# A change to a kernel

A Trainium2 kernel in Tile. Each change is traced through the code before it is run; then its result is given, and at the end why.

## The inputs

From the reference program:

~~~python
D_MODEL = 1024
BATCH = 1
SEQ = 512
DEPTH = 1
CHUNK = 64
QBLK = 128
A_QBLK = CHUNK
HEAD_DIM = 64
A_HEADS = 8
A_DIM = A_HEADS * HEAD_DIM
IDX_HEADS = 8
IDX_DIM = 64
TOPK_MAX = 256
B_HEADS = 8
B_DIM = B_HEADS * HEAD_DIM
C_HEADS = 4
C_HEAD_DIM = 128
C_DIM = C_HEADS * C_HEAD_DIM
N_MEM = 256
N_BRANCH = 3
D_FF = ((8 * D_MODEL // 3 + 255) // 256) * 256
REL_BUCKETS = 32
REL_MAX_DIST = 128
EPS = 1e-6
SPLIT_SIZES = (A_DIM, A_DIM, A_DIM, IDX_HEADS * IDX_DIM, IDX_DIM, IDX_HEADS,
               B_DIM, B_DIM, B_DIM, C_DIM, N_BRANCH * D_MODEL)
N_IN = sum(SPLIT_SIZES)
DEPTH_2 = 2
N_A = DEPTH_2 // 2
N_B = DEPTH_2 - N_A
PLE_DIM = 256
ROPE_THETA = 10000.0
A_HEADS_2 = 4
A_DQK = 128
A_DV = 256
A_QK = A_HEADS_2 * A_DQK
A_VW = A_HEADS_2 * A_DV
A_CONV = 4
A_CHUNK = 64
A_COLS = 2 * A_QK + 3 * A_VW + 2 * A_HEADS_2
B_KV_HEADS = 4
B_HD = 128
DILATED_GROUPS = ((128, 1), (512, 4), (2048, 16))
B_GROUPS = len(DILATED_GROUPS)
B_QW = B_GROUPS * B_KV_HEADS * B_HD
def setup_inputs(seed=0):
    out = dict(first_inputs(seed))
    for name, value in second_inputs(seed + 1).items():
        if name != "x":
            out[name + "_2"] = value
    return out
def setup_inputs(seed=0):
    import zlib
    import numpy as np
    out = dict(_drawn_inputs(seed))
    spreads = {}
    factors = {'b_gate': 8.0,
     'g_mem': 8.0,
     'g_mix_post': 3.319,
     'g_ffn_pre': 3.147,
     'g_ffn_post': 4.719,
     'hnorm_a_2': 3.598,
     'norm_kv_2': 8.0,
     'knorm_2': 8.0,
     'norm_b_2': 8.0,
     'qnorm_b_2': 8.0,
     'ple_norm_2': 7.307}
    for name, (base, spread) in spreads.items():
        noise = np.random.default_rng([zlib.crc32(name.encode()), seed]).standard_normal(out[name].shape)
        drawn = base * np.exp(spread * noise) if base else spread * noise
        out[name] = __import__('jax').numpy.asarray(drawn.astype(out[name].dtype))
    for name, factor in factors.items():
        out[name] = (out[name] * factor).astype(out[name].dtype)
    return out
~~~

## The kernel

This version passes the check below. Parts that the changes do not touch are left out, as marked.

~~~python
import math
from contextlib import ExitStack
import numpy as np
import concourse.bass as bass
import concourse.tile as tile
from concourse import mybir
from concourse import bass_isa
F32 = mybir.dt.float32
F32R = mybir.dt.float32r
BF = mybir.dt.bfloat16
AF = mybir.ActivationFunctionType
OP = mybir.AluOpType
PSUM = bass.MemoryType.PSUM
RMAX = bass_isa.ReduceOp.max
T = 512
# ... lines 16 to 63 left out
class K:
# ... lines 65 to 74 left out
    def mark(s, name):
        pass
# ... lines 77 to 91 left out
    def mm(s, out, l, r, start=False, stop=False):
        s.nc.tensor.matmul(out, l, r, start=start, stop=stop, skip_group_check=True)
    def mm3(s, out, l, r, start=False, stop=False):
        s.mm(out, l[0], r[0], start=start)
        s.mm(out, l[0], r[1])
        s.mm(out, l[1], r[0], stop=stop)
# ... lines 98 to 123 left out
    def w(s, *spec):
        if spec not in s.ready:
            s.pre(*spec)
        return s.ready.pop(spec)
    def blk(s, u, b, m=128):
        return (u[0][:, b * m:(b + 1) * m], u[1][:, b * m:(b + 1) * m])
    def fm_g(s, spec, xs, evac, n=T, m=128):
        u = s.w(*spec)
        ps = s.dps.tile([128, T], F32, name="dps")
        for k in range(8):
            s.mm3(ps[:m, :n], s.blk(u, k, m), (xs[0][:, k, :n], xs[1][:, k, :n]), k == 0, k == 7)
            if k == 3:
                yield
        evac(ps)
        yield
    def fm(s, *args, **kw):
        for _ in s.fm_g(*args, **kw):
            pass
    def fm4_g(s, wname, c0s, xs, evac, nk=8, mid=None, banks=None):
        with ExitStack() as c:
            if banks:
                pt = banks()
                pss = [pt[:, T * i:T * i + T] for i in range(4)]
            else:
                pp = s.pool("fm4", 4, PSUM, ctx=c)
                pss = [pp.tile([128, T], F32, name="fm4") for _ in range(4)]
            g = mid() if mid else iter(())
            for kk in range(nk // 2):
                u = s.w("fm4", wname, tuple(c0s), kk)
                for k2 in range(2):
                    k = 2 * kk + k2
                    for m in range(4):
                        s.mm3(pss[m], s.blk(u, 4 * k2 + m), (xs[0][:, k], xs[1][:, k]), k == 0, k == nk - 1)
                    if k >= 3:
                        next(g, None)
                    yield
            s.drain(g)
            for m in range(4):
                evac(m, pss[m])
# ... lines 163 to 165 left out
    def with_mid(g, mid):
        h = mid()
        for n, _ in enumerate(g):
            if n >= 3:
                next(h, None)
            yield
    @staticmethod
    def weave(main, fill):
        for n in main:
            for _ in range(n):
                next(fill, None)
    @staticmethod
    def drain(g):
        for _ in g:
# ... lines 180 to 192 left out
    def ssq(s, src, n=T):
        nc = s.nc
        with ExitStack() as c:
# ... lines 196 to 204 left out
            S = s.tmp.tile([128, T], F32, name="t512")[:, :n]
# ... lines 206 to 209 left out
    def rstd_g(s, S, n, D, bcp=None, cols=True):
        nc = s.nc
        nt = n // 128
        ps = s.aps.tile([128, T], F32, name="aps")
        bc = (bcp or s.bcp).tile([128, T], F32, name="bc")
        if not cols:
            s.mm(ps[:, :n], s.cst("ones"), S, True, True)
            s.act(bc[:, :n], ps[:, :n], AF.Ln, scale=1.0 / D, bias=s.epsc)
            s.act(bc[:, :n], bc[:, :n], AF.Exp, scale=-0.5)
            yield
            return bc, None
        for t in range(nt):
            s.mm(ps[:, t:t + 1], S[:, 128 * t:128 * t + 128], s.cst("ones")[:, 0:1], True, True)
# ... lines 223 to 231 left out
        nc.vector.tensor_copy(bc[:, :n], ps2[:, :n])
        return bc, cl
    def rstd_from(s, *args, **kw):
        g = s.rstd_g(*args, **kw)
        try:
            while True:
                next(g)
# ... lines 239 to 254 left out
    def setup(s):
# ... lines 256 to 265 left out
        s.bcp = s.pool("bc", 2)
        s.dps = s.pool("dps", 3, PSUM)
# ... lines 268 to 270 left out
        s.xs = (xsp.tile([128, 8, T], F32R, name="xh"), xsp.tile([128, 8, T], F32R, name="xl"))
        s.h = hp.tile([128, 8, T], F32, name="h")
        s.vecs = s.const.tile([128, NV], F32, name="vecs")
        s.csts = s.const.tile([128, NCST], F32, name="csts")
        s.mhalf = s.const.tile([128, 4], F32, name="mhalf")
        nc.gpsimd.memset(s.mhalf, -0.5)
        s.epsc = s.const.tile([128, 1], F32, name="epsc")
        nc.gpsimd.memset(s.epsc, EPS)
        s.identb = s.const.tile([128, 128], BF, name="identb")
        s.sticknegb = s.const.tile([128, 128], BF, name="sticknegb")
        s.chunknegb = s.const.tile([128, 128], BF, name="chunknegb")
    def mixers(s):
        nc, A = s.nc, s.A
        with ExitStack() as ph:
            s.gp = s.pool("gates", 1, ctx=ph)
            s.yp = s.pool("y", 1, ctx=ph)
            s.y32 = s.pool("y32", 2, ctx=ph)
            nc.sync.dma_start(s.vecs, A["vec"])
            x = s.h
            iq = [1536 + 128 * m for m in range(4)]
            nc.sync.dma_start(x[:, 0, :], A["x"][:, 0, :])
            s.pre("fm4", "w_in", tuple(iq), 0)
            for k in range(1, 8):
                nc.sync.dma_start(x[:, k, :], A["x"][:, k, :])
            nc.sync.dma_start(s.csts, A["cst"])
            nc.vector.tensor_copy(s.identb, s.cst("ident"))
            nc.vector.tensor_copy(s.sticknegb, s.cst("stickneg"))
            nc.vector.tensor_copy(s.chunknegb, s.cst("chunkneg"))
            s.xsplit(x, "g_mix_pre")
            s.merged = s.h
            with ExitStack() as ia:
                s.idxp = s.pool("idx", 1, ctx=ia)
                s.dsa_mem(x, iq)
                with ExitStack() as br:
                    s.stick_branch(br)
                s.dsa_topk()
                with ExitStack() as br:
                    s.dsa_branch(br)
            if s.dbg: s.dbg("merged", s.merged)
            s.mark("wout")
            for k in range(8):
                s.split(s.xs[0][:, k], s.xs[1][:, k], s.merged[:, k])
            for k in range(8):
                nc.sync.dma_start(s.h[:, k, :], A["x"][:, k, :])
            r = s.gp.tile([128, 8, T], F32, name="G")
            S = [None]
            s.fm4("w_out", [128 * m for m in range(4)], s.xs, lambda m, ps: s.post_ev(r, S, m, ps))
            for m in range(4, 8):
                s.fm(("fm", "w_out", 128 * m, 128), s.xs, lambda ps: s.post_ev(r, S, m, ps))
            s.ple_proj(0, lambda: s.post_norm(r, S, "g_mix_post"))
        if s.dbg: s.dbg("x1", s.h)
    def post_ev(s, r, S, m, ps, prev=None):
        nc = s.nc
        if prev is None:
            nc.scalar.activation(r[:, m], ps, AF.Copy)
        else:
            nc.vector.tensor_tensor(r[:, m], ps, prev, op=OP.add)
        if S[0] is None:
            S[0] = s.bcp.tile([128, T], F32, name="bc")
            nc.scalar.activation(S[0], r[:, m], AF.Square)
        else:
            t = s.tmp.tile([128, T], F32, name="t512")
            nc.scalar.activation(t, r[:, m], AF.Square)
            nc.vector.tensor_tensor(S[0], S[0], t, op=OP.add)
    def post_norm(s, r, S, g):
        nc = s.nc
        s.mark("postnorm")
        bc, _ = s.rstd_from(S[0], T, 1024, cols=False)
        for k in range(8):
            t = s.tmp.tile([128, T], F32, name="t512")
            nc.vector.scalar_tensor_tensor(t, r[:, k], s.vec(g, k), bc, op0=OP.mult, op1=OP.mult)
            nc.gpsimd.tensor_tensor(s.h[:, k], s.h[:, k], t, op=OP.add)
    def gates_g(s, b, G):
        nc = s.nc
        for m in range(8):
            yield from s.fm_g(("fm", "w_in", 4168 + 1024 * b + 128 * m, 128), s.xs,
                              lambda ps: nc.vector.tensor_tensor(G[:, m], ps, s.bc, op=OP.mult))
    def gates_sigmoid(s, b, G):
        s.table(SIGM)
        for m in range(8):
            s.act(G[:, m], G[:, m], AF.Sigmoid, bias=s.vec("b_gate", 8 * b + m))
        s.table(EXPLN)
# ... lines 353 to 365 stand in the diff
                    t = s.tmp.tile([128, T], F32, name="t512")
                    nc.vector.tensor_tensor(t, ps, G[:, m], op=OP.mult)
                    nc.gpsimd.tensor_tensor(s.merged[:, m], s.merged[:, m], t, op=OP.add)
    def ynew(s):
        return (s.yp.tile([128, 4, T], F32R, name="yh"), s.yp.tile([128, 4, T], F32R, name="yl"))
    def tokmajor_g(s, xs, wspecs, evac, ntt=4):
        with ExitStack() as c:
            pp = s.pool("vps", ntt, PSUM, ctx=c)
            pss = [pp.tile([128, T], F32, name="vps") for _ in range(ntt)]
            for kk in range(4):
                u = s.w(*wspecs, kk)
                for k2 in range(2):
                    k = 2 * kk + k2
                    w = (u[0][:, 512 * k2:512 * k2 + 512], u[1][:, 512 * k2:512 * k2 + 512])
                    for t in range(ntt):
                        x = (xs[0][:, k, 128 * t:128 * t + 128], xs[1][:, k, 128 * t:128 * t + 128])
                        s.mm3(pss[t], x, w, k == 0, k == 7)
                    yield
            for t in range(ntt):
                evac(t, pss[t])
    def stack(s, S, src):
        nc = s.nc
        for hh in range(2):
            r, o = slice(64 * hh, 64 * hh + 64), slice(64 - 64 * hh, 128 - 64 * hh)
            nc.scalar.activation(S[hh][r], src[r], AF.Copy)
            nc.vector.tensor_tensor(S[hh][o], src[r], S[hh][r].bitcast(F32), op=OP.subtract)
    def dup(s, DH, DL, src):
        nc = s.nc
        for hh in range(2):
            r, o = slice(64 * hh, 64 * hh + 64), slice(64 - 64 * hh, 128 - 64 * hh)
            nc.scalar.activation(DH[r, hh], src[r], AF.Copy)
            nc.vector.tensor_copy(DH[o, hh], DH[r, hh].bitcast(F32))
            nc.vector.tensor_tensor(DL[r, hh], src[r], DH[r, hh].bitcast(F32), op=OP.subtract)
            nc.vector.tensor_copy(DL[o, hh], DL[r, hh].bitcast(F32))
    def dsa_mem(s, x, iqc):
        nc, A = s.nc, s.A
        ip = s.idxp
        s.mark("index")
        s.pool_share = 0.5
        s.score = [None] + [ip.tile([128, 128 * (t + 1)], F32, name="score%d" % t) for t in (1, 2, 3)]
        s.maskb = [s.chunknegb] + [ip.tile([128, 128 * (t + 1)], BF, name="mask%d" % t) for t in (1, 2, 3)]
        with ExitStack() as br:
            mp = s.pool("mem", 1, ctx=br)
            mkT = mp.tile([128, 4, 256], F32, name="mkT")
            mv = mp.tile([128, 2, T], F32, name="mv")
            cq = mp.tile([128, 4, T], F32, name="cq")
            mstat = {}
            with ExitStack() as c:
                wk = s.pool("iw", 2, ctx=c)
                one = s.pool("iw1", 1, ctx=c)
                iqs = [one.tile([128, T], F32R, name="iqs%d" % h) for h in range(8)]
                def ev(m, ps):
                    q = wk.tile([128, T], F32, name="q")
                    nc.vector.tensor_tensor(q, ps, s.bc, op=OP.mult)
                    s.stack(iqs[2 * m:2 * m + 2], q)
                def mid():
                    s.bc, s.cols = yield from s.rstd_g(S, T, 1024)
                S = s.ssq(x)
                s.fm4("w_in", iqc, s.xs, ev, mid=mid)
                ikh = one.tile([128, T], F32R, name="ikh")
                ikl = one.tile([128, T], F32R, name="ikl")
                iw = one.tile([128, 32], F32, name="iw")
                iwT = one.tile([8, T], F32, name="iwT")
                def ev(ps):
                    k32 = wk.tile([128, T], F32, name="q")
                    nc.vector.tensor_tensor(k32[0:64], ps[0:64], s.bc[0:64], op=OP.mult)
                    nc.vector.tensor_tensor(k32[64:128], ps[0:64], s.bc[0:64], op=OP.mult)
                    s.split(ikh, ikl, k32)
                    nc.vector.scalar_tensor_tensor(iwT, ps[64:72], 8 ** -0.5, s.bc[64:72], op0=OP.mult, op1=OP.mult)
                s.fm(("fm", "w_in", 2048, 72), s.xs, ev, m=72)
                mh, ml = s.ynew()
                mh = mh.rearrange("p a (b n) -> p (a b) n", b=2)
                ml = ml.rearrange("p a (b n) -> p (a b) n", b=2)
                mem = s.gp.tile([128, 8, T], F32, name="G")[:, :, :256]
# ... lines 440 to 445 stand in the diff
                        nc.scalar.activation(mv[:, t], ps, AF.Copy, scale=mstat["c"][:, t:t + 1])
                    def mid():
                        mstat["b"], mstat["c"] = yield from s.rstd_g(Sm, 256, 1024, bcp=mp)
                    yield from s.with_mid(s.tokmajor_g((mh, ml), ("tm", "w_mem_kv", 512), ev, 2), mid)
                    for h in range(4):
# ... lines 451 to 459 stand in the diff
                        nc.tensor.transpose(pt[:, 8 * t:8 * t + 8], iwT[:, 128 * t:128 * t + 128],
                                            s.cst("ident")[0:8, 0:8])
                    nc.vector.tensor_copy(iw, pt[:, :32])
                    for h in range(8):
                        for t in (3, 2, 1):
                            n = 128 * (t + 1)
                            sp = sps.tile([128, T], F32, name="sps")
                            l = iqs[h][:, 128 * t:128 * t + 128]
                            s.mm(sp[:, :n], l, ikh[:, :n], start=True)
                            s.mm(sp[:, :n], l, ikl[:, :n], stop=True)
                            r = wk.tile([128, T], F32, name="r")
                            nc.scalar.activation(r[:, :n], sp[:, :n], AF.Relu, scale=0.125)
                            w = iw[:, 8 * t + h:8 * t + h + 1]
                            if h == 0:
                                nc.vector.tensor_scalar(s.score[t], r[:, :n], w, None, op0=OP.mult)
# ... lines 475 to 481 stand in the diff
                next(fill)
                s.weave(score_g(), fill)
                s.drain(fill)
                if s.dbg: s.dbg("score3", s.score[3])
            s.mark("mem")
            yh, yl = s.ynew()
            G = s.gp.tile([128, 8, T], F32, name="G")
            with ExitStack() as c:
                wk = s.pool("memw", 2, ctx=c)
                zps = s.pool("zps", 2, PSUM, ctx=c)
                ops = s.pool("ops", 2, PSUM, ctx=c)
                sc = 128 ** -0.5
                st = {}
                def logits(h):
                    z = wk.tile([128, 2, T], F32, name="z")
                    for m in range(2):
                        zp = zps.tile([128, T], F32, name="zps")
                        s.mm(zp, mkT[:, h, 128 * m:128 * m + 128], cq[:, h], True, True)
                        nc.scalar.activation(z[:, m], zp, AF.Copy)
                    mx = wk.tile([128, T], F32, name="mx")
                    nc.vector.tensor_tensor(mx, z[:, 0], z[:, 1], op=OP.max)
                    mb = wk.tile([128, T], F32, name="mb")
                    nc.gpsimd.partition_all_reduce(mb, mx, 128, RMAX)
                    for m in range(2):
                        nc.vector.tensor_tensor(z[:, m], z[:, m], mb, op=OP.subtract)
                    s.act(z, z, AF.Exp, scale=sc)
                    es = wk.tile([128, T], F32, name="es")
                    nc.gpsimd.tensor_tensor(es, z[:, 0], z[:, 1], op=OP.add)
                    st[h] = z, es
                def values(h):
                    e, es = st.pop(h)
                    op = ops.tile([128, T], F32, name="ops")
                    for m in range(2):
                        s.mm(op, mv[:, m, 128 * h:128 * h + 128], e[:, m], m == 0, m == 1)
                    dp = ops.tile([128, T], F32, name="ops")
                    s.mm(dp, s.cst("ones"), es, True, True)
                    rd = s.tmp.tile([128, T], F32, name="t512")
                    s.act(rd, dp, AF.Ln)
                    s.act(rd, rd, AF.Exp, scale=-1.0)
                    y = s.y32.tile([128, T], F32, name="y32")
                    nc.vector.tensor_tensor(y, op, rd, op=OP.mult)
                    if s.dbg: s.dbg("attC%d" % h, y)
                    s.split(yh[:, h], yl[:, h], y)
# ... lines 525 to 536 stand in the diff
    def dsa_topk(s):
        nc = s.nc
        for t in (1, 2, 3):
            n = 128 * (t + 1)
            w = s.score[t]
            nc.gpsimd.memset(w[0:64, n - 64:n], LOWEST)
            for it in range(16):
                m8 = s.small.tile([128, 8], F32, name="m8")
                nc.vector.max(m8, w)
                nc.vector.match_replace(w, m8, w, SENT)
            nc.vector.tensor_scalar(s.maskb[t], w, SENT, NEG, op0=OP.not_equal, op1=OP.mult)
    def stick_branch(s, br):
        nc = s.nc
        s.mark("stick")
        s.pool_share, s.hi_dve = 0.5, True
        vp = s.pool("bv", 1, ctx=br)
        v = vp.tile([128, 4, T], F32, name="v")
        keep = vp.tile([128, 1280], BF, name="keep")
        nc.gpsimd.memset(keep, 1.0)
        for c in (0, 256, 384, 768):
            nc.gpsimd.memset(keep[:, c:c + 1], 0.0)
# ... lines 558 to 572 stand in the diff
            KH = pr.tile([128, 2, T], F32R, name="KH")
            KL = pr.tile([128, 2, T], F32R, name="KL")
            pairs[j] = QS, KH, KL
            def evq(ps):
                q = s.tmp.tile([128, T], F32, name="t512")
                nc.vector.scalar_tensor_tensor(q, ps, 0.125, s.bc, op0=OP.mult, op1=OP.mult)
                s.stack(QS, q)
            def evk(ps):
                k = s.tmp.tile([128, T], F32, name="t512")
                nc.vector.tensor_tensor(k, ps, s.bc, op=OP.mult)
                s.dup(KH, KL, k)
            yield from s.fm_g(("fm", "w_in", 2120 + 128 * j, 128), s.xs, evq)
            yield from s.fm_g(("fm", "w_in", 2632 + 128 * j, 128), s.xs, evk)
        def logits(h):
            j, hh = divmod(h, 2)
            QS, KH, KL = pairs[j]
            zt = zpp.tile([128, 3 * T], F32, name="z")
            z = zt[:, :1280]
            for t in (3, 2, 0, 1):
                n = 128 * (t + 1)
                o = zt[:, QOFF[t]:QOFF[t] + n]
                q = QS[hh][:, 128 * t:128 * t + 128]
                s.mm(o, q, KH[:, hh, :n], start=t != 0)
                s.mm(o, q, KL[:, hh, :n])
                s.mm(o[:, n - 128:], s.sticknegb, s.identb, stop=True)
            e = wk.tile([128, 1280], F32, name="e")
            nc.scalar.activation(e, z, AF.Abs)
            s.act(e, e, AF.Exp, scale=-1.0)
            s.act(e, e, AF.Ln, bias=1.0)
            nc.vector.scalar_tensor_tensor(e, z, 0.0, e, op0=OP.max, op1=OP.add)
            c = wk.tile([128, 1280], F32, name="c")
            nc.vector.tensor_tensor_scan(c[:, ::-1], keep, e[:, ::-1], 0.0, op0=OP.mult, op1=OP.add)
            nc.vector.tensor_tensor(c, z, c, op=OP.subtract)
            s.act(c, c, AF.Exp)
            st[h] = c
        def transp(h):
            a = st[h]
            aT = w1.tile([128, 1280], F32, name="aT")
            for lo, n, ii, pool in ((0, 512, (0,), s.aps), (512, 512, (1, 3), s.dps), (1024, 256, (2,), s.dps)):
                ps = pool.tile([128, T], F32, name=("aps" if pool is s.aps else "dps"))
                for i in ii:
                    for t in range(i, 4):
                        c = TOFF[i] - lo + 128 * (t - i)
                        nc.tensor.transpose(ps[:, c:c + 128], a[:, QOFF[t] + 128 * i:QOFF[t] + 128 * i + 128],
                                            s.cst("ident"))
                nc.scalar.activation(aT[:, lo:lo + n], ps[:, :n], AF.Copy)
            st[h] = aT
        def values(h):
            j, hh = divmod(h, 2)
            a = st.pop(h)
            o = ops.tile([128, T], F32, name="o")
            for i in range(4):
                s.mm(o[:, 128 * i:], v[:, i, 128 * j:128 * j + 128], a[:, TOFF[i]:TOFF[i] + TW[i]], i == 0, i == 3)
            if hh == 0:
                ys[j] = s.y32.tile([128, T], F32, name="y32")
            r = slice(64 * hh, 64 * hh + 64)
            nc.scalar.activation(ys[j][r], o[r], AF.Copy)
            if hh:
                if s.dbg: s.dbg("attB%d" % j, ys[j])
                s.split(yh[:, j], yl[:, j], ys[j])
        def main():
            for h in range(8):
                logits(h)
                yield 2
                if h:
                    transp(h - 1)
# ... lines 639 to 646 stand in the diff
        def fill():
# ... lines 648 to 660 stand in the diff
    def dsa_branch(s, br):
        nc, A = s.nc, s.A
        s.mark("dsa")
        s.pool_share, s.hi_dve = 0.5, False
        vp = s.pool("av", 1, ctx=br)
        v = vp.tile([128, 4, 4, 192], F32, name="v")
        nc.gpsimd.memset(v[:, :, :, 64:128], 1.0)
        def ev(t, ps):
            p4 = ps.rearrange("p (a b c) -> p a b c", a=4, b=2)
            for b in range(2):
                nc.scalar.activation(v[:, t, :, 128 * b:128 * b + 64], p4[:, :, b, :], AF.Copy,
# ... lines 672 to 686 stand in the diff
            QH = pr.tile([128, 2, T], F32R, name="QH")
            QL = pr.tile([128, 2, T], F32R, name="QL")
            pairs[j] = KS, QH, QL
            def evq(ps):
                q = s.tmp.tile([128, T], F32, name="t512")
                nc.vector.tensor_tensor(q, ps, s.bc, op=OP.mult)
                s.dup(QH, QL, q)
            def evk(ps):
                k = s.tmp.tile([128, T], F32, name="t512")
                nc.vector.tensor_tensor(k, ps, s.bc, op=OP.mult)
                s.stack(KS, k)
            yield from s.fm_g(("fm", "w_in", 128 * j, 128), s.xs, evq)
            yield from s.fm_g(("fm", "w_in", 512 + 128 * j, 128), s.xs, evk)
        def logits(h):
            j, hh = divmod(h, 2)
            KS, QH, QL = pairs[j]
            strip = wk.tile([128, T], F32, name="strip")
            nc.sync.dma_start(strip, A["relb"][h])
            zt = zpp.tile([128, 3 * T], F32, name="z")
            for i in (0, 1, 3, 2):
                zi = zt[:, TOFF[i]:TOFF[i] + TW[i]]
                k = KS[hh][:, 128 * i:128 * i + 128]
                s.mm(zi, k, QH[:, hh, 128 * i:], start=i != 3)
                s.mm(zi, k, QL[:, hh, 128 * i:])
                for t in range(i, 4):
                    s.mm(zi[:, 128 * (t - i):128 * (t - i) + 128],
                         s.maskb[t][:, 128 * i:128 * i + 128] if t else s.chunknegb, s.identb, stop=t == 3)
            l = wk.tile([128, 1280], F32, name="l")
            for i in range(4):
                sl = slice(TOFF[i], TOFF[i] + TW[i])
                nc.vector.scalar_tensor_tensor(l[:, sl], zt[:, sl], 0.125, strip[:, :TW[i]],
                                               op0=OP.mult, op1=OP.add)
            mx = w1.tile([128, T], F32, name="mx")
            nc.vector.tensor_copy(mx[:, :128], l[:, :128])
            nc.vector.tensor_tensor(mx[:, 128:], l[:, 128:512], l[:, 512:896], op=OP.max)
            nc.vector.tensor_tensor(mx[:, 256:], mx[:, 256:], l[:, 1024:1280], op=OP.max)
            nc.vector.tensor_tensor(mx[:, 384:], mx[:, 384:], l[:, 896:1024], op=OP.max)
            mb = wk.tile([128, T], F32, name="mb")
            nc.gpsimd.partition_all_reduce(mb, mx, 128, RMAX)
            for i in range(4):
                sl = slice(TOFF[i], TOFF[i] + TW[i])
                nc.vector.tensor_tensor(l[:, sl], l[:, sl], mb[:, 128 * i:], op=OP.subtract)
            s.act(l, l, AF.Exp)
            st[h] = l
        def values(h):
            j, hh = divmod(h, 2)
            a = st.pop(h)
            o = ops.tile([128, T], F32, name="o")
            for i in range(4):
                s.mm(o[:, 128 * i:], v[:, i, j, 64 * hh:64 * hh + 128], a[:, TOFF[i]:TOFF[i] + TW[i]],
                     i == 0, i == 3)
            if hh == 0:
                ys[j] = s.y32.tile([128, T], F32, name="y32")
            r, d = slice(64 * hh, 64 * hh + 64), slice(64 - 64 * hh, 128 - 64 * hh)
            rd = s.tmp.tile([128, T], F32, name="t512")
            s.act(rd[r], o[d], AF.Ln)
            s.act(rd[r], rd[r], AF.Exp, scale=-1.0)
            nc.vector.tensor_tensor(ys[j][r], o[r], rd[r], op=OP.mult)
            if hh:
                if s.dbg: s.dbg("attA%d" % j, ys[j])
                s.split(yh[:, j], yl[:, j], ys[j])
        def main():
            for h in range(8):
                logits(h)
                yield 3
                if h:
                    values(h - 1)
            yield 4
            values(7)
        def fill():
            g = s.gates_g(0, G)
            for j in range(1, 4):
                yield from proj(j)
                for _ in range(2):
# ... lines 761 to 768 stand in the diff
        s.up("w_up_a", yh, yl, G, False)
        s.pool_share = 0.0
    def ffn(s):
        nc = s.nc
        s.mark("ffn")
        xs = s.xs
        with ExitStack() as ph:
            fp = s.pool("f", 1, ctx=ph)
            rp = s.pool("fr", 1, ctx=ph)
            wk = s.pool("fw", 2, ctx=ph)
            s.xsplit(s.h, "g_ffn_pre")
            st = {}
            def mid():
                S = s.ssq(s.h)
                yield
                st["bc"] = (yield from s.rstd_g(S, T, 1024, cols=False))[0]
                s.table(SILU)
            r = rp.tile([128, 8, T], F32, name="r")
            S = [None]
            def gate(pg):
                g = wk.tile([128, T], F32, name="g")
                nc.vector.tensor_tensor(g, pg, st["bc"], op=OP.mult)
                s.act(g, g, AF.Silu)
                nc.gpsimd.tensor_tensor(g, g, st["bc"], op=OP.mult)
                return g
            for half in range(2):
                fh = fp.tile([128, 11, T], F32R, name="fh")
                fl = fp.tile([128, 11, T], F32R, name="fl")
                def act(i, g, pu):
                    f = wk.tile([128, T], F32, name="f")
                    nc.vector.tensor_tensor(f, pu, g, op=OP.mult)
                    s.split(fh[:, i], fl[:, i], f)
                i0 = 0
                gs = {}
                if half == 0:
                    def ev(m, ps):
                        if m < 2:
                            gs[m] = gate(ps)
                        else:
                            act(m - 2, gs[m - 2], ps)
                    s.fm4("w_ffn_in", [0, 128, 2816, 2944], xs, ev, mid=mid)
                    i0 = 2
                for i in range(i0, 11):
                    m = 11 * half + i
                    def evg(ps):
                        gs[i] = gate(ps)
                    s.fm(("fm", "w_ffn_in", 128 * m, 128), xs, evg)
                    s.fm(("fm", "w_ffn_in", 2816 + 128 * m, 128), xs, lambda ps: act(i, gs[i], ps))
                u = None
                for m in range(8):
                    ps = s.dps.tile([128, T], F32, name="dps")
                    for k in range(11):
                        b = 11 * m + k
                        if b % 8 == 0:
                            u = s.w("ffo", half, b // 8)
                        s.mm3(ps, s.blk(u, b % 8), (fh[:, k], fl[:, k]), k == 0, k == 10)
                    if half == 0:
                        nc.scalar.activation(r[:, m], ps, AF.Copy)
                    else:
                        s.post_ev(r, S, m, ps, r[:, m])
            s.table(EXPLN)
            s.ple_proj(1, lambda: s.post_norm(r, S, "g_ffn_post"))
        if s.dbg: s.dbg("x2", s.h)
    def mlstm(s):
        nc, A = s.nc, s.A
        s.mark("mlstm")
        xs = s.xs
        S = s.ssq(s.h)
        with ExitStack() as ph:
            qp = s.pool("mq", 1, ctx=ph)
            s.xsplit(s.h, "norm_a")
            st = {}
            def mid():
                st["bc"], st["cols"] = yield from s.rstd_g(S, T, 1024)
            qk = qp.tile([128, 8, T], F32, name="qk")
            v = qp.tile([128, 4, 1024], F32, name="v")
            nM = qp.tile([4, T], F32, name="M4")
            en = qp.tile([4, T], F32, name="en4")
            uc = qp.tile([128, 16], F32, name="uc")
            with ExitStack() as c3:
                cp = s.pool("cb", 2, ctx=c3)
                cb = [cp.tile([128, T + 4], F32, name="cb") for _ in range(2)]
                for i in range(2):
                    nc.gpsimd.memset(cb[i][:, 0:4], 0.0)
                def conv(m, ps):
                    c = cb[m % 2]
                    nc.vector.tensor_tensor(c[:, 4:], ps, st["bc"], op=OP.mult)
# ... lines 856 to 861 left out
                bc, cols = st["bc"], st["cols"]
                gp = s.pool("mg", 1, ctx=c3)
                ig, fg, e, one4, b, u = [gp.tile([4, T], F32, name="g%d" % i) for i in range(6)]
                def ev(ps):
                    nc.vector.tensor_tensor(ig, ps[0:4], bc[0:4], op=OP.mult)
                    nc.vector.tensor_scalar(ig, ig, s.vec("b_i")[0:4], None, op0=OP.add)
                    nc.vector.tensor_tensor(fg, ps[32:36], bc[32:36], op=OP.mult)
# ... lines 869 to 880 left out
                s.fm(("mg",), xs, ev, m=64)
                for m in range(4, 8):
                    s.fm(("fm2", "w_in_a_2", 128 * m, 128), xs, lambda ps: conv(m, ps))
# ... lines 884 to 896 left out
            for m in range(8):
                s.fm(("fm2", "w_in_a_2", 2048 + 128 * m, 128), xs,
                     lambda ps: nc.vector.tensor_tensor(o[:, m], ps, bc, op=OP.mult))
# ... lines 900 to 903 left out
            with ExitStack() as c2:
# ... lines 905 to 923 left out
                def weights(h):
                    E, Mb = hs[h]
                    zt = zpp.tile([128, 4 * T], F32, name="z")
                    for i in (0, 1, 3, 2):
                        s.mm(zt[:, TOFF[i]:TOFF[i] + TW[i]], qk[:, 4 + h, 128 * i:128 * i + 128], qk[:, h, 128 * i:],
# ... lines 929 to 936 left out
                def values(h):
                    E = hs[h][0]
                    for d in range(2):
                        nm = s.dps.tile([128, T], F32, name="dps")
                        for i in range(4):
                            s.mm(nm[:, 128 * i:], v[:, i, 256 * h + 128 * d:256 * h + 128 * d + 128],
                                 E[:, TOFF[i]:TOFF[i] + TW[i]], i == 0, i == 3)
                        nc.vector.tensor_tensor(o[:, 2 * h + d], nm, o[:, 2 * h + d], op=OP.mult)
                def norm(h):
                    _, ws, Mb = hs[h]
                    dn = s.aps.tile([128, T], F32, name="aps")
                    s.mm(dn, s.cst("ones"), ws, True, True)
# ... lines 949 to 959 left out
                def head_norm(h):
                    hb, _ = yield from s.rstd_g(hs.pop(h), T, 256, cols=h >= 2)
# ... lines 962 to 970 left out
                def main():
# ... lines 972 to 988 left out
                    next(g)
                    norm(3)
                    next(out)
                    s.drain(g)
                    finish((4, 5))
                    next(out)
                    next(out)
                    g = head_norm(3)
                    next(out)
                    next(g)
                    next(out)
# ... lines 1000 to 1004 left out
                def fill():
                    for m in range(8):
                        yield from s.fm_g(("fm2", "w_in_a_2", 3072 + 128 * m, 128), xs,
                                          lambda ps: nc.vector.tensor_tensor(z[:, m], ps, bc, op=OP.mult))
                out = s.fm4_g("w_out_a_2", [128 * m for m in range(4)], xs, ev,
                              banks=lambda: zpp.tile([128, 4 * T], F32, name="z"))
                s.weave(main(), fill())
            for m in range(4, 8):
                s.fm(("fm2", "w_out_a_2", 128 * m, 128), xs, lambda ps: ev(m, ps))
            s.table(EXPLN)
        if s.dbg: s.dbg("h1", s.h)
    def ple_proj(s, l, between):
        nc, A = s.nc, s.A
        s.mark("plep")
        with ExitStack() as ph:
# ... lines 1020 to 1026 left out
            for g in range(2):
                u = s.w("plew", l, g)
                for mm in range(4):
                    m = 4 * g + mm
                    ps = s.dps.tile([128, T], F32, name="dps")
                    for k in range(2):
                        s.mm3(ps, s.blk(u, 2 * mm + k), (ph_[:, k], pl_[:, k]), k == 0, k == 1)
# ... lines 1034 to 1038 left out
    def ple(s, l):
        nc, A = s.nc, s.A
        s.mark("ple%d" % l)
        with ExitStack() as ph:
# ... lines 1043 to 1048 left out
            S = s.ssq(s.h)
            st = {}
            def mid():
                st["bc"] = (yield from s.rstd_g(S, T, 1024, cols=False))[0]
                s.table(SIGM)
            def ev(m, ps):
                g = wk.tile([128, T], F32, name="g")
                nc.vector.tensor_tensor(g, ps, st["bc"], op=OP.mult)
# ... lines 1057 to 1062 left out
            for m in range(4, 8):
                s.fm(("pleg", l, m), xs, lambda ps: ev(m, ps))
# ... lines 1065 to 1067 left out
    def dilated(s):
        nc, A = s.nc, s.A
        s.mark("dil")
        xs = s.xs
        s.pool_share = 0.5
        S = s.ssq(s.h)
        with ExitStack() as ph:
# ... lines 1075 to 1087 left out
            def rope(ps, g, dst, dstp, x, sq):
                nc.vector.tensor_tensor(x, ps, st["bc"], op=OP.mult)
                nc.scalar.activation(sq, x, AF.Square)
                def rest():
                    a = s.aps.tile([128, T], F32, name="aps")
                    s.mm(a, s.cst("ones"), sq, True, True)
# ... lines 1094 to 1113 left out
            def mid():
                st["bc"], st["cols"] = yield from s.rstd_g(S, T, 1024)
            with ExitStack() as c:
# ... lines 1117 to 1121 left out
                for _ in s.tokmajor_g(xs, ("tm2", "w_kv_2", 512), lambda t, ps: nc.scalar.activation(
# ... lines 1123 to 1126 left out
            bc = st["bc"]
# ... lines 1128 to 1142 left out
            def q_g(h, g):
                n = 0
                for _ in s.fm_g(("fm2", "w_in_b_2", 512 * g + 128 * h, 128), xs, lambda ps: qev(h, g, ps)):
# ... lines 1146 to 1149 left out
            def z_g(m):
                n = 0
                for _ in s.fm_g(("fm2", "w_in_b_2", 1536 + 128 * m, 128), xs,
                                lambda ps: nc.vector.tensor_tensor(zsb[:, m], ps, bc, op=OP.mult)):
# ... lines 1154 to 1157 left out
            def fill():
                for h in range(1, 4):
                    for g in range(3):
                        yield from q_g(h, g)
                    if h == 2:
                        yield from z_g(0)
                for m in range(1, 4):
                    yield from z_g(m)
# ... lines 1166 to 1170 left out
            def logits(h):
                q1, q23 = qt[h]
                zt = zpp.tile([128, 4 * T], F32, name="z")
                for i in range(4):
                    n = 256 if i < 3 else 128
                    s.mm(zt[:, 256 * i:256 * i + n], kT[:, h, 128 * i:128 * i + 128], q1[:, 128 * i:128 * i + n],
                         start=i in (0, 2), stop=True)
                for c in range(4):
                    s.mm(zt[:, 1024 + 256 * c:1280 + 256 * c], kTp[:, h, 128 * c:128 * c + 128],
# ... lines 1180 to 1213 left out
            def values(h):
                a, a23, ws = hs.pop(h)
                ot = s.dps.tile([128, T], F32, name="dps")
                hsl = slice(128 * h, 128 * h + 128)
                for i in range(4):
                    n = 256 if i < 3 else 128
                    s.mm(ot[:, 128 * i:128 * i + n], v[:, i, hsl], a[:, 256 * i:256 * i + n], i == 0, i == 3)
                oc = s.dps.tile([128, T], F32, name="dps")
                for c in range(4):
                    s.mm(oc[:, 128 * c:128 * c + 128], vq[:, c, hsl], a23[:, 128 * c:128 * c + 128], c == 0, c == 3)
                dn = s.aps.tile([128, T], F32, name="aps")
                s.mm(dn, s.cst("ones"), ws, True, True)
# ... lines 1226 to 1233 left out
            def main():
# ... lines 1235 to 1254 left out
                next(out)
                next(out)
                values(3)
                finish(3)
                next(out)
# ... lines 1260 to 1265 left out
            f = fill()
            s.weave(main(), f)
            s.pool_share = 0.0
            for j in (2, 3):
                u = s.w("rows2", "w_out_b_2", j)
                for mm in range(2):
                    m = 2 * j + mm
                    ps = s.dps.tile([128, T], F32, name="dps")
                    for k in range(4):
                        s.mm3(ps, s.blk(u, 4 * mm + k), (xs[0][:, k], xs[1][:, k]), k == 0, k == 3)
                    ev(m, ps)
        if s.dbg: s.dbg("h3", s.h)
def unit_array(inp, spec):
    kind = spec[0]
    out = np.zeros((128, 1024), np.float32)
    if kind in ("fm", "fm2", "pleg"):
# ... lines 1282 to 1291 left out
    elif kind in ("rows", "rows2"):
# ... lines 1293 to 1357 left out
def kernel(**inputs):
    import concourse.bacc as _bacc
    import concourse.tile as _tile
    from concourse.bass_utils import run_bass_kernel_spmd as _run
# ... lines 1362 to 1371 left out
~~~

## The check

Each version is built for the chip and then run in the instruction-level simulator with its race detector on. The run must end, and the outputs must be finite and agree with the reference within bounds. A version can fail by a data race, a semaphore race, a deadlock, NaN or inf, wrong values, a read of memory that it has not written, or a refusal by the build. The simulator fills memory that was never written with NaN and refuses most reads of bytes that still belong to an earlier tile. Tile gives a tile its slot at its first write; tiles of one tag take their slots in the order in which the code first writes them, while other ready work may be reordered; a deadlock over slots is found when the kernel is built.

## Change 1, to the kernel above

~~~diff
--- before.py
+++ after.py
@@ -353,13 +353,21 @@
     def up(s, wname, yh, yl, G, first):
         nc = s.nc
         s.mark("up")
+        us, pss = {}, {}
+        def prods(m, ks):
+            if m // 2 not in us:
+                us[m // 2] = s.w("rows", wname, m // 2)
+            if m not in pss:
+                pss[m] = s.dps.tile([128, T], F32, name="dps")
+            for k in ks:
+                s.mm3(pss[m], s.blk(us[m // 2], 4 * (m % 2) + k), (yh[:, k], yl[:, k]), k == 0, k == 3)
+        for m in range(3):
+            prods(m, range(3))
         for j in range(4):
-            u = s.w("rows", wname, j)
             for mm in range(2):
                 m = 2 * j + mm
-                ps = s.dps.tile([128, T], F32, name="dps")
-                for k in range(4):
-                    s.mm3(ps, s.blk(u, 4 * mm + k), (yh[:, k], yl[:, k]), k == 0, k == 3)
+                prods(m, (3,) if m < 3 else range(4))
+                ps = pss[m]
                 if first:
                     nc.vector.tensor_tensor(s.merged[:, m], ps, G[:, m], op=OP.mult)
                 else:
@@ -440,6 +448,9 @@
                 nc.sync.dma_start(mem, A["mem"])
                 s.xsplit(mem, "g_mem", 256, to=(mh, ml))
                 Sm = s.ssq(mem, 256)
+                def cq_g(h):
+                    return s.fm_g(("fm", "w_in", 3656 + 128 * h, 128), s.xs,
+                                  lambda ps: nc.vector.tensor_tensor(cq[:, h], ps, s.bc, op=OP.mult))
                 def mem_g():
                     s.mark("mem")
                     def ev(t, ps):
@@ -451,9 +462,8 @@
                         yield from s.fm_g(("fm", "w_mem_kv", 128 * h, 128), (mh, ml),
                                           lambda ps: nc.vector.tensor_tensor(mkT[:, h], ps[:, :256],
                                                                              mstat["b"][:, :256], op=OP.mult), 256)
-                    for h in range(4):
-                        yield from s.fm_g(("fm", "w_in", 3656 + 128 * h, 128), s.xs,
-                                          lambda ps: nc.vector.tensor_tensor(cq[:, h], ps, s.bc, op=OP.mult))
+                    yield from cq_g(0)
+                    yield from cq_g(1)
                 def score_g():
                     pt = s.aps.tile([128, T], F32, name="aps")
                     for t in range(4):
@@ -475,7 +485,8 @@
                             else:
                                 nc.vector.scalar_tensor_tensor(s.score[t], r[:, :n], w, s.score[t],
                                                                op0=OP.mult, op1=OP.add)
-                        yield 2
+                            if t < 3:
+                                yield 1
                 sps = s.pool("sps", 2, PSUM, ctx=c)
                 fill = mem_g()
                 next(fill)
@@ -525,12 +536,16 @@
                 def main():
                     for h in range(4):
                         logits(h)
-                        yield 3
+                        yield 4
                         if h:
                             values(h - 1)
-                    yield 3
+                    yield 4
                     values(3)
-                fill = s.gates_g(2, G)
+                def fill_g():
+                    yield from cq_g(2)
+                    yield from cq_g(3)
+                    yield from s.gates_g(2, G)
+                fill = fill_g()
                 s.weave(main(), fill)
                 s.drain(fill)
         s.yC, s.GC = (yh, yl), G
@@ -558,15 +573,11 @@
         s.drain(s.tokmajor_g(s.xs, ("tm", "w_in", 3144),
                              lambda t, ps: nc.scalar.activation(v[:, t], ps, AF.Copy, scale=s.cols[:, t:t + 1])))
         s.gates_sigmoid(2, s.GC)
-        s.up("w_up_c", s.yC[0], s.yC[1], s.GC, True)
-        s.mark("stick")
         pr = s.pool("bp", 2, ctx=br)
         wk = s.pool("bw", 2, ctx=br)
         w1 = s.pool("bw1", 1, ctx=br)
         zpp = s.pool("zps", 1, PSUM, ctx=br)
         ops = s.pool("ops", 1, PSUM, ctx=br)
-        yh, yl = s.ynew()
-        G = s.gp.tile([128, 8, T], F32, name="G")
         pairs, st, ys = {}, {}, {}
         def proj(j):
             QS = [pr.tile([128, T], F32R, name="QS%d" % i) for i in range(2)]
@@ -639,8 +650,7 @@
                 yield 1
                 if h:
                     values(h - 1)
-                yield h % 2
-            yield 2
+            yield 4
             transp(7)
             yield 1
             values(7)
@@ -648,13 +658,15 @@
             g = s.gates_g(1, G)
             for j in range(1, 4):
                 yield from proj(j)
-                for _ in range(4):
+                for _ in range(4 if j < 2 else 2):
                     yield next(g)
             yield from g
         s.drain(proj(0))
+        s.up("w_up_c", s.yC[0], s.yC[1], s.GC, True)
+        s.mark("stick")
+        yh, yl = s.ynew()
+        G = s.gp.tile([128, 8, T], F32, name="G")
         f = fill()
-        next(f)
-        next(f)
         s.weave(main(), f)
         s.drain(f)
         s.yB, s.GB = (yh, yl), G
@@ -672,15 +684,11 @@
                                      scale=s.cols[:, t:t + 1])
         s.drain(s.tokmajor_g(s.xs, ("tm", "w_in", 1024), ev))
         s.gates_sigmoid(1, s.GB)
-        s.up("w_up_b", s.yB[0], s.yB[1], s.GB, False)
-        s.mark("dsa")
         pr = s.pool("ap", 2, ctx=br)
         wk = s.pool("aw", 2, ctx=br)
         w1 = s.pool("aw1", 1, ctx=br)
         zpp = s.pool("zps", 1, PSUM, ctx=br)
         ops = s.pool("ops", 1, PSUM, ctx=br)
-        yh, yl = s.ynew()
-        G = s.gp.tile([128, 8, T], F32, name="G")
         pairs, st, ys = {}, {}, {}
         def proj(j):
             KS = [pr.tile([128, T], F32R, name="KS%d" % i) for i in range(2)]
@@ -761,8 +769,11 @@
                     yield next(g)
             yield from g
         s.drain(proj(0))
+        s.up("w_up_b", s.yB[0], s.yB[1], s.GB, False)
+        s.mark("dsa")
+        yh, yl = s.ynew()
+        G = s.gp.tile([128, 8, T], F32, name="G")
         f = fill()
-        next(f)
         s.weave(main(), f)
         s.drain(f)
         s.gates_sigmoid(0, G)
~~~

### Trace

1. The hunks in order.
 - `up`: adds `prods`, dicts `us` and `pss`; three "dps" tiles opened with k=0..2, then k=3 one at a time; weight units ("rows", wname, j).
 - `dsa_mem`: adds `cq_g(h)`, writing `cq[:, h]` through "dps".
 - `mem_g`: runs `cq_g(0)` and `cq_g(1)` only.
 - `score_g`: `yield 2` per head becomes `yield 1` after t=2 and after t=1.
 - mem `main`: 3 becomes 4; the fill is now cq 2, cq 3, then `gates_g(2, G)`.
 - `stick_branch`: `up("w_up_c")`, `ynew()` and the "G" tile move behind pool opening and `proj(0)`; `yield h % 2` goes, `yield 2` becomes 4, gate steps become 4/2/2, two `next(f)` go.
 - `dsa_branch`: the same move for `w_up_b`; one `next(f)` goes.

2. `up`, by hand. First loop: m=0 pops unit 0 and opens dps A with k=0 (start), 1, 2. m=1 uses the same unit with blocks 4..6 in dps B. m=2 pops unit 1 and opens dps C. Second loop: m=0 calls `prods(0, (3,))`, block 3, stop, then the evacuation reads `pss[0]`. m=1 takes block 7 of unit 0. m=2 takes block 3 of unit 1. m=3 calls `range(4)`: `us[1]` exists, and a fourth "dps" tile is created. m=4 and 5 pop unit 2; m=6 and 7 pop unit 3. Every m gets k=0..3 once, k=0 first with start.

3. Does holding three of the three "dps" slots lock? The pool is `s.pool("dps", 3, PSUM)`. The fourth tile's first write is m=3, k=0. It needs A's release, which is the `tensor_tensor(..., ps, G[:, m], ...)` of m=0, traced before m=3 and dependent on nothing in m=3. No other generator holds a "dps" tile at any call: `s.drain(proj(0))` precedes two calls, and `s.drain(f)` the third. Three accumulation groups are open together, each in its own bank, because a tile is padded to a bank. The Trainium skill's PSUM page says `first_mm` clears only the bank containing its output, so B's start leaves A's partial sum alone. Closed.

4. Two weight units are now live at once, 0 and 1. Unit 0's last read is m=1, k=3, after unit 1's first read. The unit pool's size and `pre` are in lines left out. Pop order of units inside `up` remains 0, 1, 2, 3. No matmul reading unit 0 waits for any unit beyond 1, so a fetch that waits for unit 0's slot cannot block it as long as two slots exist. The class's `pre`/`ready` pairing fetches ahead, which points to more than one slot, but the number is not printed. It remains a residual doubt.

5. `cq_g` split. Is `cq[:, 2]` written before `logits(2)` reads it? Each `fm_g` yields twice: after k=3, and after `evac`. After `logits(0)`, `yield 4` gives nexts 1..4: cq 2 evacuated at 2, cq 3 at 4. Then `logits(1)`, nexts 5..8 on gates, then `logits(2)`. Both columns stand written before even `logits(1)`. Columns 0 and 1 come from `mem_g`, finished by `s.drain(fill)` before "memw" opens. The lambda's `h` is the parameter of `cq_g`, so late binding does no harm. Total steps: fill 2·2 + 16 = 20, main 4·4 + 4 = 20.

6. Are the sources of cq 2 and 3 still alive there? `s.xs` is only rewritten at "wout". `s.bc` is read by `gates_g` in the same place. `cq` belongs to pool `mp` on `br`, which encloses this block. PSUM in the block: dps 3, zps 2, ops 2 plus aps; the added work uses only "dps". Matmul operands are SBUF `xs`, and the vector op has one PSUM input and one SBUF input, which is legal. Closed.

7. `score_g` pacing. Per head it yields after t=2 and t=1; t=3 does not yield. That is 2·8 = 16 nexts, as before. `pt` from aps is written and read out by `tensor_copy(iw, ...)` before the first yield. The two earlier `next(fill)` reach only tokmajor's second yield, while `with_mid` starts stepping `mid` at n>=3, so `rstd_g` holds no aps tile then. Each `sp` is read by its Relu before the yield. `mem_g` now has 8+8+4 = 20 steps; two are taken first, 16 in the weave, and the drain does the rest, so vps closes well inside. Its pool opens after "sps" and closes first. Closed.

8. `stick_branch` order. `proj(0)` reads `s.xs` and `s.bc`, and writes pr tiles, t512 and dps; it touches none of yC, GC or merged. `gates_sigmoid(2, s.GC)` still precedes `up`. "yh", "yl" and "G" have one slot each: the new tiles' first writes (`values(1)`'s split, `gates_g(1, G)`) are traced after `up` has read the old tiles. The closures `yh`, `yl`, `G` are bound before `fill()` or `main()` runs a line. PSUM at `up`: zps 3 + ops 1 + dps 3, plus aps, the set that `main` itself uses; tokmajor's vps pool is closed before these open. SBUF peak is unchanged, since the same tiles and pools coexist in `main`.

9. Stick counts without the two priming nexts. Each h now gives 2+1 = 3 nexts. `logits(2)` comes after 6: proj(1) takes nexts 1..4. Gates take 5..8. proj(2) takes 9..12, and `logits(4)` comes after 12. Is next 12 really past the k evacuation? The second `fm_g` yields at 11 after k=3, and at 12 after `evac(ps)`, so `s.dup(KH, KL, k)` is traced. Gates 13..14, proj(3) 15..18, and `logits(6)` after 18: again exact, with no slack but complete. The remaining gates are 19..28, and main offers 24+4+1 = 29; `next(fill, None)` absorbs the extra.

10. Slots of pr (bufs 2) in stick: proj(2)'s first write is at next 10, after `logits(3)` is traced; it needs pairs[0], last read by `logits(1)`. proj(3)'s is at 16, needing pairs[1], last read by `logits(3)`. Neither reuse waits on a later reader. `transp` takes two "dps" tiles, each evacuated at once, beside at most one held by a suspended `fm_g`. "aT" (one slot): `values(h-1)` precedes `transp(h)`; for h=7, `values(6)` precedes the final `yield 4` and `transp(7)`. `c` has two slots: `logits(h)` needs the slot of h-2, freed by `transp(h-2)`, traced earlier. Closed.

11. `dsa_branch` without its priming next: 3 per head. proj(1) takes 1..4 before `logits(2)` at 6; gates 5..6; proj(2) 7..10 before `logits(4)` at 12; gates 11..12; proj(3) 13..16 before `logits(6)` at 18. The pr reuses fall at next 8 and next 14, after `logits(1)` and `logits(3)`. `up("w_up_b")` still follows `gates_sigmoid(1, s.GB)` and precedes the "G" and "yh" reuse. merged gains branch b after branch c wrote every m with `first` True, so its reads are of written bytes. `s.bc`, read by `proj(0)`, was also read by stick's gates. Closed.

12. Weighing. No fault appears on any printed line. The riskiest new access is the read of `pairs[2]` and `pairs[3]` in stick's `logits(4)` and `logits(6)`, reached with zero spare steps; the `yield` after `evac(ps)` in `fm_g`, hit by nexts 12 and 18, closes it. The remaining doubt is the unprinted weight-unit pool under two held units and a changed fetch order. The forecast is that the version passes.

Verdict before the run: it passes the check (chance of passing: 90 in 100).

### Result

The version passed the check.

## Why change 1 passed

A near version read memory that it had not written, or went out of bounds:

~~~text
RuntimeError: Attempt to read data for sbuf tensor KH_2197 (id: 264) accessed memory that's potentially conflicting with
  - KH_1705 (line 584, 
~~~

From that version to this one:

~~~diff
--- before.py
+++ after.py
@@ -659,5 +659,5 @@
             for j in range(1, 4):
                 yield from proj(j)
-                for _ in range(4):
+                for _ in range(4 if j < 2 else 2):
                     yield next(g)
             yield from g
~~~

The change could most easily have broken at stick's `logits(6)`. It reads `QS, KH, KL = pairs[3]`, and `pairs[j]` is set before `evk` has filled those tiles.

With `yield h % 2` and the two `next(f)` gone, `main` gives three fill steps per head, so 18 come before `logits(6)`. With `for _ in range(4 if j < 2 else 2)`, the fill spends 4 on `proj(1)`, 4 on gates, 4 on `proj(2)`, 2 on gates and 4 on `proj(3)`. That is exactly 18, and `evac(ps)` runs before `fm_g`'s last yield.

The near version kept `range(4)`, so `proj(3)` takes steps 17 to 20: `evq` runs at 18 and `evk` at 20. `logits(6)` is then traced with QS written but KH not. The message names a KH tile, `KH_2197`, on bytes tied to `KH_1705`. Pool "bp" has two slots, so these are likely the tiles of `proj(3)` and `proj(1)`.

The rule comes from the check: most reads of bytes that still belong to an earlier tile are refused, and the matmul's read of KH is one of them. Tile orders accesses as traced, so it cannot put a later write before the read.

The older kernel kept `range(4)` safely: 2 priming steps plus 21 from `main` gave 23 before `logits(6)`, against 20 needed.

On a chip. No chip run of this version is shown, and a pass in the simulator leaves that open.

The trace in hindsight. The forecast was right. Step 9 decided it: it counted `proj(3)` at 15 to 18 against `logits(6)` after 18, and step 12 named that read as the riskiest. The near run fits that zero slack, since two more gate steps broke it. Step 4 rested on left-out lines: that `pre`/`ready` "points to more than one slot" was a guess. The pass settles that units 0 and 1 can be held together in `up` as this build lays them out, and that three open "dps" groups do not lock.

To carry over. When a change alters the yields of a woven main or fill generator, or drops its priming steps, recount the fill steps before each consumer against the step at which the last evacuation writes its tile, since the `pairs[j]` entry exists earlier.
